# Stick-breaking attention layer with input norm, gating, output projection, final norm

A Trainium2 kernel in raw Bass, and a series of changes to it. Each change is traced through the code, then its result is given.

The kernel normalises x into split high and low parts in `hT`, then works through eight head pairs of 16 slots each; a prologue projects the first pair's k, v and q, and a tail finishes the last pair. PE projects weights into `proj_ps`, forms scores in `z_ps`, transposes the weights of the attention and multiplies them with the values; ACT evacuates projections into `stage` and applies the activation functions. DVE splits operands, scans and sums, while Pool forms low weight parts, the attention weights and the gated outputs. SP loads weights, moves key copies and passes gated outputs through DRAM, and a last loop multiplies by `w_out`, adds x and applies the final norm. Every order between engines comes from counting semaphores, each wait naming the count that its producer has then reached.

## The inputs

The reference program's inputs, by name, type and shape:

~~~text
x: float32 [1, 1024, 1024]
norm_g: float32 [1, 1024]
sb_w_in: float32 [1, 1024, 4096]
sb_w_out: float32 [1, 1024, 1024]
hg_w_in: float32 [0, 1024, 4096]
hg_lb_logits: float32 [1, 1024]
hg_norm_g: float32 [0, 1024]
hg_w_out: float32 [0, 1024, 1024]
m2_w_in: float32 [0, 1024, 6176]
m2_conv_w: float32 [0, 4, 4096]
m2_conv_b: float32 [0, 4096]
m2_dt_bias: float32 [0, 32]
m2_a_log: float32 [0, 32]
m2_d: float32 [0, 32]
m2_norm_g: float32 [0, 2048]
m2_w_out: float32 [0, 2048, 1024]
ret_w_in: float32 [0, 1024, 6144]
ret_w_out: float32 [0, 2048, 1024]
final_g: float32 [1024]
~~~

## The kernel

This version passes the check below. Parts that the changes do not touch are left out, as marked.

~~~python
from contextlib import ExitStack
import concourse.bass as bass
from concourse import mybir
ALU = mybir.AluOpType
ACT = mybir.ActivationFunctionType
F32 = mybir.dt.float32
F32R = mybir.dt.float32r
U8 = mybir.dt.uint8
P = 128
D = 1024
S = 1024
HEADS = 16
HD = D // HEADS
PAIRS = HEADS // 2
KB = D // P
HALF = 512
GQ = HALF // P
SLOTS = 16
EPS = 1e-6
SCALE = HD ** -0.5
UNITS0 = 3
T_PER_PAIR, AV_PER_PAIR = 26, 24
# ... lines 23 to 36 left out
STEADY, LAST = plan(True), plan(False)
FIRST_SKIPS = 8
def t_base(p):
    if isinstance(p, int) and p == PAIRS:
        return t_base(PAIRS - 1) + T_PER_PAIR - 2
    return T_PER_PAIR * p + (2 - FIRST_SKIPS)
def av_base(p):
    return AV_PER_PAIR * p - FIRST_SKIPS
def is_last(p):
    return isinstance(p, int) and p == PAIRS - 1
def is_tail(p):
    return isinstance(p, int) and p == PAIRS
def is_first(p):
    return isinstance(p, int) and p == 0
def wait(eng, sem, value):
    if not isinstance(value, int) or value > 0:
        eng.wait_ge(sem, value)
def units_at(p, s):
    if isinstance(p, int) and (p == 0 and s < 4 or p == PAIRS and s >= 4):
        return []
    return (LAST if isinstance(p, int) and p >= PAIRS - 1 else STEADY)[s][1]
def av_at(p, s):
    if s > 0:
        return units_at(p, s - 1)
    return [] if is_first(p) else [(-1, -1, 1, 0, GQ - 1)]
def v_t_at(p, s):
    return None if isinstance(p, int) and p >= PAIRS - 1 else STEADY[s][0]
def proj_slots(p):
    return range(SLOTS // 2) if is_last(p) else range(SLOTS)
def proj_part(p, s):
    if is_last(p):
        return s // 4, 2 * (s % 4), 2 * (s % 4) + 1
    return (s % 4) // 2, 4 * (s % 2), 4 * (s % 2) + 3
def kind_of(p, s):
    return "g" if is_last(p) else "kvqg"[s // 4]
def evac_at(p, s):
    if s % 2 or is_tail(p) or (is_first(p) and s == 0):
        return None
    number = 2 * UNITS0 + 8 * p + s // 2 - 1
    if s == 0:
        return "g", 1, number
    if is_last(p):
        return ("g", s // 4 - 1, 2 * UNITS0 + 8 * p + s // 4 - 1) if s in (4, 8) else None
    return kind_of(p, s - 1), ((s - 1) % 4) // 2, number
def gate_at(p, s):
    evac = evac_at(p, s)
    if not evac or evac[0] != "g":
        return None
    return evac[1], 2 * p - 1 if s == 0 else 2 * p + evac[1]
PROLOGUE = (("k", 0), ("v", 0), ("k", 1), ("v", 1), ("q", 0), ("q", 1))
X_ACT = [(3, 0), (3, 1), (6, 0), (7, 0), (6, 1), (7, 1)]
X_DVE = [(0, 0), (1, 0), (2, 0), (0, 1), (1, 1), (2, 1), (4, 0), (5, 0), (4, 1), (5, 1)]
X_SCALED = {piece: (of, at + 1) for of, pieces in enumerate((X_DVE, X_ACT)) for at, piece in enumerate(pieces)}
XT_BEHIND = 3
WARM_UP = 34
BANKS = 5
LAST_TILE = 2 * KB - 1
PIECES = (slice(0, HALF // 2), slice(HALF // 2, HALF))
ACT_COLS = 344
LAST_PIECES = (slice(ACT_COLS, 684), slice(684, S))
def pieces_of(n):
    return PIECES if n == LAST_TILE else (slice(0, HALF),)
PARTIAL_TILES = 3
ORDER = [*range(PARTIAL_TILES, KB), *range(PARTIAL_TILES), *range(KB, 2 * KB)]
EARLY = [(n, b) for n in [*range(PARTIAL_TILES), *ORDER[:BANKS]] for b in range(PAIRS - 1)]
EARLY_BY_SLOT = {(PAIRS - 1, s): n for s, n in zip(range(8, 16), (7, 3, 2, 2, 4, 3, 4, 3))}
EARLY_BY_SLOT |= {(PAIRS, s): 4 for s in range(5)}
X_COUNT = [sum(ORDER[m] >= PARTIAL_TILES for m in range(at % 4, at + 1, 4)) for at in range(2 * KB)]
PARTIAL_SLOTS = (8, 11, 13)
WO_RING = 4
WO_BY_SLOT = {1: (0,), 2: (1,), 3: (2,), 4: (3,), 5: (4,), 6: (5,), 7: (6,), 9: (7,)}
LATE_PRODUCT, LATE_HI, LATE_LO = 8, 9, 10
LATE_SIGMOID = 10
WO_TAIL = {1: (8, 9), 2: (10,), 3: (11,), 4: (12, 13)}
WO_AFTER = (14, 15)
LATE_GATES = {1: 0, 10: 4, 12: 8}
def z_offset(i):
    return 2 * P if P * (i + 1) == HALF + P else 0
def stick_breaking_layer(nc, x, norm_g, w_in, w_out, final_g, out):
    o_hi_dram = nc.dram_tensor("o_hi_scratch", [PAIRS, P, S], F32).ap()
    o_lo_dram = nc.dram_tensor("o_lo_scratch", [PAIRS, P, S], F32).ap()
    with ExitStack() as ctx:
        def sb(name, shape, dt=F32):
            return ctx.enter_context(nc.sbuf_tensor(name, shape, dt))
        def ps(name, shape, dt=F32):
            return ctx.enter_context(nc.psum_tensor(name, shape, dt))
        def sem(name):
            return ctx.enter_context(nc.semaphore(name))
# ... lines 125 to 143 left out
        with nc.sbuf_tensor("w_split", [P, 2, 2, KB, P], F32R) as w_split:
# ... lines 145 to 149 left out
        def x_piece(b, part):
            return x_blocks[b][:, part * HALF:(part + 1) * HALF]
        def q_of(par, hh):
            return arena[:, par, 0, hh * S:(hh + 1) * S]
        def k_of(par, hh, swapped):
            return arena[:, par, 2 if swapped else 1, hh * S:(hh + 1) * S]
        def v_of(par):
            return arena[:, par, 3, :].rearrange("p (b x d) -> p b x d", b=KB, x=4)
        def w_out_of(half, hl):
            return arena[:, half, 2 * hl:2 * hl + 2, :].rearrange("p a (b n) -> p (a b) n", n=HALF)
# ... lines 160 to 226 left out
        def wait_wo(eng, n):
            eng.wait_ge(wo_loaded[n % WO_RING], 16 * (n // WO_RING + 1))
            eng.wait_ge(z_ready, SLOTS * (PAIRS - 1 + n // KB))
        def wait_values(eng, n):
            if n % KB >= KB // 2:
                eng.wait_ge(av_done, AV_PER_PAIR * (PAIRS - 1 + n // KB))
        def wo_lo_part(engine, n):
            engine.tensor_tensor(w_out_of(n // KB, 1)[:, n % KB, :], wo_raw[:, n % WO_RING, :],
                                 w_out_of(n // KB, 0)[:, n % KB, :].bitcast(F32), ALU.subtract
                                 ).then_inc(wo_ready, 1)
        def home_of(n):
            return w_raw[:, n, :] if n < 2 else stage[:, n - 2, :]
        def squares_of(n, piece):
            column = n if piece == 0 else KB
            return ssq[:, column:column + 1]
        y_half = a_g[1][:, :, :].rearrange("p a (b n) -> p (a b) n", b=2)
        def y_of(n):
            return y_half[:, n, :] if n < KB else gate[:, (n % 2) * HALF:(n % 2 + 1) * HALF]
        def out_of(b):
            return [stage[:, 0, :], stage[:, 1, :]] if b % 2 else [oT[:, 0:HALF], oT[:, HALF:S]]
        last_out = stage[:, :, :].rearrange("p a n -> p (a n)")
        def split_of(p, half):
            if is_tail(p):
                cols = slice(half * HALF, (half + 1) * HALF)
                return hT[:, 0, PAIRS - 1, cols], hT[:, 1, PAIRS - 1, cols]
            return o_split[:, 0, :], o_split[:, 1, :]
        def load_x_block(eng, b):
            eng.dma_start(x_blocks[b], x[b * P:(b + 1) * P, :]).then_inc(x_loaded[b], 16)
# ... lines 255 to 266 left out
        def _(sp):
            wo_v = w_out.rearrange("(b p) n -> b p n", p=P)
            def load_w(n, half, buf, columns):
                wait(sp, w_ready, n - 1)
                sp.dma_start(w_raw[:, buf, :], w_in[bass.ds(columns, 1), half, :, :]
                             .rearrange("a p n -> (a p) n")).then_inc(w_loaded[buf], 16)
            def swap_k(p, par):
                sp.wait_ge(qk_split, 4 * p + 2)
                wait(sp, z_ready, SLOTS * p - SLOTS)
                for hh in range(2):
                    for to in range(2):
# ... lines 278 to 291 left out
            def slot(p, par, s):
                if s % 4 < 2 and not (isinstance(p, int) and p >= PAIRS - 1):
                    m = s // 4
                    columns = p + (2 * KB + 1, 1, 3 * KB, KB + 2)[m]
                    load_w(2 * (UNITS0 + 1 + m) + 8 * p + s % 4, s % 4, s % 4, columns)
                if s in (3, 7) and not is_first(p) and not is_tail(p):
                    half = s // 4
                    sp.wait_ge(o_lo, 2 * p - 1 + half)
                    for dram, hl in ((o_hi_dram, 0), (o_lo_dram, 1)):
                        sp.dma_start(dram[bass.ds(p - 1, 1), :, half * HALF:(half + 1) * HALF]
                                     .rearrange("a p n -> (a p) n"),
                                     o_split[:, hl, :].bitcast(F32)).then_inc(o_stored, 16)
                if s == 5 and not (isinstance(p, int) and p >= PAIRS - 1):
                    swap_k(p + 1, 1 - par)
# ... lines 306 to 318 left out
            def load_wo(n):
                if n == 0:
                    sp.wait_ge(proj_done, 2 * UNITS0 + 8 * (PAIRS - 1))
                wait(sp, wo_ready, n - WO_RING + 1)
                sp.dma_start(wo_raw[:, n % WO_RING, :], wo_v[n % KB, :, (n // KB) * HALF:(n // KB + 1) * HALF]
                             ).then_inc(wo_loaded[n % WO_RING], 16)
            def load_o(half, b):
                cols = slice(half * HALF, (half + 1) * HALF)
                for dram, hl in ((o_hi_dram, 0), (o_lo_dram, 1)):
                    sp.dma_start(hT[:, hl, b, cols].bitcast(F32), dram[b, :, cols]).then_inc(o_loaded[half][b], 16)
            def load_xs(n):
                if n < 2:
                    sp.wait_ge(w_ready, 2 * UNITS0 + 2 + 8 * (PAIRS - 1))
                else:
                    sp.wait_ge(gate_ready, 2 * PAIRS - 3 + n)
                sp.dma_start(home_of(n), x[n * P:(n + 1) * P, 0:HALF]).then_inc(xs_loaded[n], 16)
            for n in range(WO_RING + 1):
                load_wo(n)
            slot(PAIRS - 1, 1, 3)
            load_wo(5)
            sp.wait_ge(proj_done, 2 * UNITS0 + 8 * (PAIRS - 1) + 1)
            sp.wait_ge(o_stored, 64 * (PAIRS - 2))
            for b in range(3):
                load_o(0, b)
            load_wo(6)
            for b in range(3, PAIRS - 2):
                load_o(0, b)
            sp.wait_ge(o_stored, 64 * (PAIRS - 2) + 32)
            load_o(0, PAIRS - 2)
            load_xs(0)
            load_wo(7)
            load_xs(1)
            load_xs(2)
            slot(PAIRS - 1, 1, 7)
            sp.wait_ge(proj_done, 2 * UNITS0 + 8 * (PAIRS - 1) + 2)
            sp.wait_ge(o_stored, 64 * (PAIRS - 1))
            for b in range(PAIRS - 1):
                load_o(1, b)
            def load_x(n):
                wait(sp, y_sum, n - 3)
                if n == 0:
                    sp.wait_ge(t_done, t_base(PAIRS))
                if ORDER[n] < PARTIAL_TILES:
                    return
                b, nh = ORDER[n] % KB, ORDER[n] // KB
                sp.dma_start(a_g[0][:, n % 4, :], x[b * P:(b + 1) * P, nh * HALF:(nh + 1) * HALF]
                             ).then_inc(xr_loaded[n % 4], 16)
            for n in range(KB, KB + WO_RING):
                load_wo(n)
            sp.wait_ge(a_ready, SLOTS * PAIRS)
            sp.dma_start(rest[:, 1, 0:S], final_g.rearrange("(a n) -> a n", a=1).to_broadcast([P, S])
                         ).then_inc(fg_loaded, 16)
            for n in range(4):
                load_x(n)
            for n in range(KB + WO_RING, 2 * KB):
                load_wo(n)
            for n in range(4, 2 * KB):
                load_x(n)
            for piece, cols in enumerate(LAST_PIECES):
                sp.wait_ge(out_ready, KB + piece)
                sp.dma_start(out[S - P:S, cols], last_out[:, cols]).then_inc(stored[(KB - 1) % 2], 16)
        @block.tensor
        def _(pe):
            def project_pass(ring, bank, half, b, n):
                wl, hl = ((0, 0), (0, 1), (1, 0))[n]
                return nc.tensor.matmul(bank[:, :], w_split[:, ring, wl, b, :],
                                        hT[:, hl, b, half * HALF:(half + 1) * HALF],
                                        start=(b == 0 and n == 0), stop=(b == KB - 1 and n == 2))
            def project(ring, bank, half, b):
                for n in range(3):
                    mm = project_pass(ring, bank, half, b, n)
                return mm
            def transpose_v(t_index, t_bank, half_index, buf):
                pe.wait_ge(stage_ready, half_index + 1)
                wait(pe, t_lo, t_index - 1)
                for b in range(GQ):
                    last = nc.tensor.transpose(t_ps[t_bank][:, b * P:(b + 1) * P],
                                               stage[:, buf, b * P:(b + 1) * P], ident[:, :])
                last.then_inc(t_done, 1)
# ... lines 398 to 431 left out
            for h, (kind, half) in enumerate(PROLOGUE):
                unit = "kvq".index(kind)
                wait(pe, stage_ready, h - 1)
                if h == 0:
                    mm = project_first()
# ... lines 437 to 456 left out
            early = list(EARLY)
            def project_out(n, b, piece=0):
                nh, tokens = n // KB, slice((n % KB) * P, (n % KB + 1) * P)
                at = ORDER.index(n) + piece
# ... lines 461 to 470 left out
                if b == first:
                    if n == 0 and partial:
                        pe.wait_ge(stage_ready, 2 * UNITS0 + 8 * (PAIRS - 1) + 2)
                    elif partial or at == 0:
                        pe.wait_ge(partial_sum, n)
# ... lines 476 to 481 left out
                    mm = nc.tensor.matmul(bank[:, cols], hT[:, ol, b, tokens], w_out_of(nh, wl)[:, b, cols],
                                          start=(b == first and m == 0), stop=(b == last and m == 2))
                if partial and b == last:
                    mm.then_inc(partial_done, 1)
                return mm
            def scores(p, par, s):
                hh, i = s // 8, s % 8
                width = P * (i + 1)
                if s == 0:
                    pe.wait_ge(qk_split, 4 * p + (3 if is_first(p) else 4))
                    pe.wait_ge(k_swapped, 64 * p + 64)
                    if is_first(p):
                        pe.wait_ge(xt_lo, 2 * KB)
                if is_first(p) and s == GQ:
                    pe.wait_ge(qk_split, 4)
                wait(pe, beta_ready, SLOTS * p + s - 1)
                z, q, first = z_ps[s % 2], q_of(par, hh)[:, i * P:(i + 1) * P], z_offset(i)
                for c in range(0, first + width, HALF):
                    c0, c1 = max(c, first), min(c + HALF, first + max(width, 2 * P))
                    for swapped in (False, True):
                        mm = nc.tensor.matmul(z[:, c0:c1], q, k_of(par, hh, swapped)[:, c0 - first:c1 - first],
                                              start=not swapped, stop=swapped)
                mm.then_inc(z_ready, 1)
            def project_part(p, s):
                half, b0, b1 = proj_part(p, s)
                unit = 0 if is_last(p) else s // 4
                if half == 0:
                    pe.wait_ge(w_ready, 2 * UNITS0 + 8 * p + 2 * unit + b0 // 4 + 1)
                if b0 == 0:
                    pe.wait_ge(stage_ready, 2 * UNITS0 + 8 * p + 2 * unit + half - (is_first(p) and s == 0))
                for b in range(b0, b1 + 1):
                    mm = project((UNITS0 + unit) % 2, proj_ps, half, b)
                if b1 == KB - 1:
                    mm.then_inc(proj_done, 1)
            def slot(p, par, s):
                if not is_tail(p):
                    for block in {0: (s, s + 1), 1: ()}.get(s % 8, (s,)):
                        scores(p, par, block)
                if v_t_at(p, s) is not None:
                    t = v_t_at(p, s)
                    transpose_v(t_base(p) + t, t % 2, 2 * UNITS0 + 8 * p + 2 + (s == 8), int(s == 8))
                if not is_tail(p) and s in proj_slots(p):
                    project_part(p, s)
                if isinstance(p, int):
                    for _ in range(EARLY_BY_SLOT.get((p, s), 0)):
                        project_out(*early.pop(0))
                for t, av, ahh, grp, j in av_at(p, s):
                    apar = 1 - par if s < 5 else par
                    pe.wait_ge(t_lo, t_base(p) + t + 1)
                    if j == 0:
                        group = {1: -1, 5: 0, 9: 1, 13: 2}[s]
                        wait(pe, o_summed, 4 * p + group)
                    rel = max(0, j - GQ * grp)
                    for hl in range(2):
                        if rel == GQ - 1:
                            c, moving = HALF - 2 * P, aT_pad[:, hl, :]
                        else:
                            c = rel * P
                            moving = aT[:, av % 2, hl, c:HALF]
                        mm = nc.tensor.matmul(o_ps[:, c:HALF], v_of(apar)[:, j, 2 * ahh:2 * ahh + 2, :]
                                              .rearrange("p x d -> p (x d)"), moving,
                                              start=(j == 0 and hl == 0),
                                              stop=(j == GQ * (grp + 1) - 1 and hl == 1))
                    mm.then_inc(av_done, 1)
                for t, av, thh, grp, j in units_at(p, s):
                    wait(pe, t_lo, t_base(p) + t - 1)
                    if j == 0:
                        pe.wait_ge(a_ready, SLOTS * p + (0 if s < 4 else 4 * (s // 4)))
                    for i2 in range(max(0, j - GQ * grp), GQ):
                        last = nc.tensor.transpose(t_ps[t % 2][:, i2 * P:(i2 + 1) * P],
                                                   a_g[grp][:, i2, j * P:(j + 1) * P], ident[:, :])
                    last.then_inc(t_done, 1)
# ... lines 554 to 562 left out
        def _(act):
# ... lines 564 to 568 left out
            def root(cols, ready, count):
                act.wait_ge(ready, count)
                nc.scalar.activation(rstd[:, cols], ssq[:, cols], ACT.Abs_reciprocal_sqrt, scale=1.0 / D,
                                     bias=eps_col[:, :]).then_inc(root_ready, 1)
            nc.scalar.activation(newton[:, 0:1], eps_col[:, :], ACT.Abs_reciprocal_sqrt).then_inc(table_loaded, 1)
            def square_x(n, b):
                act.wait_ge(x_loaded[b], 16)
# ... lines 576 to 578 left out
            def hi_x(n):
                half, b = n // KB, n % KB
                act.wait_ge(xt_done, n + 1)
                nc.scalar.activation(hT[:, 0, b, half * HALF:(half + 1) * HALF], z_banks[n % 4][:, :],
                                     ACT.Copy, scale=g_col[:, b:b + 1]).then_inc(xt_hi, 1)
# ... lines 584 to 587 left out
            def scale_x(pieces):
                for b, part in pieces:
                    nc.scalar.activation(x_piece(b, part), x_piece(b, part), ACT.Copy, scale=rstd[:, b:b + 1]
                                         ).then_inc(x_scaled_act, 1)
# ... lines 592 to 602 left out
            def v_hi(par, half, t_index, t_bank):
                act.wait_ge(t_done, t_index + 1)
                nc.scalar.activation(v_of(par)[:, GQ * half:GQ * half + GQ, 0:4:3, :],
                                     t_ps[t_bank][:, :].rearrange("p (b x d) -> p b x d", b=GQ, x=2),
                                     ACT.Copy).then_inc(t_hi, 1)
            def to_stage(bank, h, buf):
                act.wait_ge(proj_done, h + 1)
                nc.scalar.activation(stage[:, buf, :], bank[:, :], ACT.Copy).then_inc(stage_ready, 1)
            for h, (kind, half) in enumerate(PROLOGUE):
                if h in (2, 4):
                    act.wait_ge(qk_split, h // 2)
                if h in (3, 5):
                    act.wait_ge(t_done, h // 2)
                to_stage((proj_ps, o_ps)[h % 2], h, h % 2)
                if h == 0:
                    for n in range(KB, 2 * KB):
                        hi_x(n)
                if h == 2:
                    nc.scalar.activation(newton[:, 0:1], eps_col[:, :], ACT.Sigmoid)
                if h in (3, 5):
                    v_hi(0, h // 2 - 1, h // 2 - 1, h // 2 - 1)
            def heads_hi(kind, par, half):
                cols = slice(half * HALF, (half + 1) * HALF)
                for hh in range(2):
                    rows = slice(HD * hh, HD * hh + HD)
                    to = q_of(par, hh) if kind == "q" else k_of(par, hh, False)
                    last = nc.scalar.activation(to[rows, cols], stage[rows, half, :], ACT.Copy)
                last.then_inc(qk_hi, 1)
            def split_hi_w(ring, part, unit):
                act.wait_ge(proj_done, 2 * unit - 2)
                act.wait_ge(w_loaded[part], 16 * unit + 16)
                nc.scalar.activation(w_split[:, ring, 0, 4 * part:4 * part + 4, :],
                                     w_raw[:, part, :].rearrange("p (b n) -> p b n", b=4), ACT.Copy
                                     ).then_inc(w_hi, 1)
            act.wait_ge(w_hi, 2 * UNITS0 + 2)
            def slot(p, par, s):
                evac = evac_at(p, s)
                if evac:
                    kind, half, h = evac
                    if kind == "g" and (s == 0 or not is_last(p)):
                        act.wait_ge(qk_split, 4 * p + (4 if s == 0 else 7 + half))
                    elif kind == "v":
                        act.wait_ge(qk_split, 4 * p + 5 + half)
                    elif kind == "q":
                        act.wait_ge(t_done, t_base(p) + STEADY[8 if half else 6][0] + 1)
                    elif is_first(p):
                        act.wait_ge(qk_split, 4)
                    else:
                        act.wait_ge(gate_ready, 2 * p - 1 + half)
                    to_stage(proj_ps, h, half)
                    if kind in "kq":
                        act.wait_ge(stage_ready, h + 1)
                        heads_hi(kind, 1 - par, half)
                gate_slot = {8: None, LATE_SIGMOID: 8}.get(s, s) if is_last(p) else s
                if gate_slot is not None and gate_at(p, gate_slot):
                    half, number = gate_at(p, gate_slot)
                    act.wait_ge(stage_ready, evac_at(p, gate_slot)[2] + 1)
                    wait(act, o_gated, number - 1)
                    nc.scalar.activation(gate[:, half * HALF:(half + 1) * HALF], stage[:, half, :],
                                         ACT.Sigmoid).then_inc(gate_sig, 1)
                if s % 4 == 1 and av_at(p, s - 1) and (not is_tail(p) or s < 9):
                    _, av, ohh, grp, _ = av_at(p, s - 1)[-1]
                    act.wait_ge(av_done, av_base(p) + av + 1)
                    if ohh == 0:
                        wait(act, o_lo, 2 * p - 1 + grp)
                    rows = slice(HD * ohh, HD * ohh + HD)
                    other = slice(HD - HD * ohh, 2 * HD - HD * ohh)
                    nc.scalar.activation(oT[rows, grp * HALF:(grp + 1) * HALF], o_ps[other, :],
                                         ACT.Copy).then_inc(o_shift, 1)
                for t, av, _, grp, j in (units_at(p, s - 1) if s else av_at(p, 0)):
                    rel = max(0, j - GQ * grp)
                    act.wait_ge(t_done, t_base(p) + t + 1)
                    wait(act, av_done, av_base(p) + av - 1)
                    to = aT_pad[:, 0, P:2 * P] if rel == GQ - 1 else aT[:, av % 2, 0, rel * P:HALF]
                    nc.scalar.activation(to, t_ps[t % 2][:, rel * P:HALF], ACT.Copy).then_inc(t_hi, 1)
                if s in (2, LATE_HI if is_last(p) else 6) and not is_first(p):
                    half = int(s > 2)
                    act.wait_ge(o_gated, 2 * p - 1 + half)
                    if not is_tail(p):
                        wait(act, o_stored, 64 * (p - 1) + 32 * half)
                    nc.scalar.activation(split_of(p, half)[0], oT[:, half * HALF:(half + 1) * HALF],
                                         ACT.Copy).then_inc(o_hi, 1)
                if is_tail(p):
                    return
                hh, i = s // 8, s % 8
                width, grp, first = P * (i + 1), i // GQ, z_offset(i)
# ... lines 689 to 705 left out
            for at, n in enumerate(ORDER):
                for piece, cols in enumerate(pieces_of(n)):
                    act.wait_ge(y_sum, at + piece + 1)
                    wait(act, y_squared, at + piece)
                    nc.scalar.activation(rest[:, 0, cols], y_of(n)[:, cols], ACT.Square,
                                         accum_out=squares_of(n, piece)).then_inc(y_squared, 1)
                if n >= KB:
                    b = n - KB
                    act.wait_ge(y_squared, at + piece + 1)
                    act.wait_ge(base_ready, b + 1 + piece)
                    nc.scalar.activation(rstd[:, b:b + 1], squares_of(n, piece), ACT.Abs_reciprocal_sqrt, scale=1.0 / D,
                                         bias=mean_sq[:, b:b + 1]).then_inc(root_ready, 1)
                    act.wait_ge(y_weighted, 2 * b + 1)
                    if b < KB - 1:
# ... lines 720 to 722 left out
                        act.wait_ge(out_ready_act, b + 1)
                        act.dma_start(out[b * P:(b + 1) * P, 0:HALF], out_of(b)[0]).then_inc(stored[b % 2], 16)
                        act.wait_ge(out_ready, b + 1)
                        act.dma_start(out[b * P:(b + 1) * P, HALF:S], out_of(b)[1]).then_inc(stored[b % 2], 16)
                        continue
                    act.wait_ge(root_ready, 2 + KB)
                    nc.scalar.activation(last_out[:, 0:ACT_COLS], last_out[:, 0:ACT_COLS], ACT.Copy,
                                         scale=rstd[:, b:b + 1]).then_inc(last_rough, 1)
                    act.wait_ge(last_rough, 1)
                    act.wait_ge(rstd_ready, 3 * (b + 2) + 2)
                    nc.scalar.activation(last_out[:, 0:ACT_COLS], last_out[:, 0:ACT_COLS], ACT.Copy,
                                         scale=newton[:, b:b + 1]).then_inc(out_ready_act, 1)
                    act.wait_ge(out_ready_act, KB)
                    act.dma_start(out[S - P:S, 0:ACT_COLS], last_out[:, 0:ACT_COLS]).then_inc(stored[b % 2], 16)
            for odd in range(2):
                act.wait_ge(stored[odd], 16 * (KB + odd))
        @block.vector
        def _(dve):
            def split_hi_w(ring, part):
                nc.vector.tensor_copy(w_split[:, ring, 0, 4 * part:4 * part + 4, :],
                                      w_raw[:, part, :].rearrange("p (b n) -> p b n", b=4)).then_inc(w_hi, 1)
            def rsqrt(cols, n):
                r, m, t = rstd[:, cols], mean_sq[:, cols], newton[:, cols]
                nc.vector.tensor_scalar(m, ssq[:, cols], 1.0 / D, EPS, ALU.mult, ALU.add).then_inc(mean_ready, 1)
                dve.wait_ge(root_ready, n + 1)
                dve.wait_ge(mean_ready, n + 1)
                nc.vector.tensor_tensor(t, r, r, ALU.mult).then_inc(rstd_ready, 1)
                dve.wait_ge(rstd_ready, 3 * n + 1)
                nc.vector.scalar_tensor_tensor(t, t, -0.5, m, ALU.mult, ALU.mult).then_inc(rstd_ready, 1)
                dve.wait_ge(rstd_ready, 3 * n + 2)
                nc.vector.scalar_tensor_tensor(r, t, 1.5, r, ALU.add, ALU.mult).then_inc(rstd_ready, 1)
                dve.wait_ge(rstd_ready, 3 * n + 3)
            nc.vector.memset(aT_pad[:, :, 0:P].bitcast(F32), 0.0)
# ... lines 756 to 762 left out
            def scale_x(pieces):
                for b, part in pieces:
                    nc.vector.tensor_scalar(x_piece(b, part), x_piece(b, part), rstd[:, b:b + 1], None,
                                            ALU.mult).then_inc(x_scaled, 1)
            def lo_x(n):
                half, b = n // KB, n % KB
# ... lines 769 to 773 left out
            def next_w(n):
                dve.wait_ge(w_loaded[n % 2], 16 * (n // 2 + 1))
                split_hi_w((n // 2) % 2, n % 2)
# ... lines 777 to 798 left out
            def heads_hi(kind, par, half, h, buf):
                dve.wait_ge(stage_ready, h + 1)
                cols = slice(half * HALF, (half + 1) * HALF)
                for hh in range(2):
                    rows = slice(HD * hh, HD * hh + HD)
                    to = q_of(par, hh) if kind == "q" else k_of(par, hh, False)
                    last = nc.vector.tensor_copy(to[rows, cols], stage[rows, buf, :])
                last.then_inc(qk_hi, 1)
            def heads_lo(kind, par, half, buf, count):
                dve.wait_ge(qk_hi, count)
                cols = slice(half * HALF, (half + 1) * HALF)
                for hh in range(2):
# ... lines 811 to 813 left out
                    last = nc.vector.tensor_tensor(to[other, cols], stage[rows, buf, :],
                                                   to[rows, cols].bitcast(F32), ALU.subtract)
                last.then_inc(qk_split, 1)
            def v_lo(par, half, t_index, t_bank):
                dve.wait_ge(t_hi, t_index + 1)
# ... lines 819 to 838 left out
            def wo_hi_part(n):
                wait_wo(dve, n)
                nc.vector.tensor_copy(w_out_of(n // KB, 0)[:, n % KB, :], wo_raw[:, n % WO_RING, :]).then_inc(wo_hi, 1)
            def gate_product(half, number):
                dve.wait_ge(gate_sig, number + 1)
                cols = slice(half * HALF, (half + 1) * HALF)
                nc.vector.tensor_tensor(gate[:, cols], stage[:, half, :], gate[:, cols], ALU.mult
                                        ).then_inc(gate_ready, 1)
            def out_lo(p, half):
                dve.wait_ge(o_hi, 2 * p - 1 + half)
# ... lines 849 to 851 left out
            def heads_out(p, s):
                if s % 4 == 1 and av_at(p, s - 1) and (not is_tail(p) or s < 9):
# ... lines 854 to 858 left out
                    nc.vector.tensor_tensor(oT[rows, cols], o_ps[rows, :], oT[rows, cols], ALU.add
                                            ).then_inc(o_summed, 1)
                for t, av, _, grp, j in (units_at(p, s - 1) if s else av_at(p, 0)):
                    rel = max(0, j - GQ * grp)
# ... lines 863 to 869 left out
            def slot(p, par, s):
                if is_last(p):
                    heads_out(p, s)
                evac = evac_at(p, s)
                if evac:
                    kind, half, h = evac
                    if kind in "kq":
                        heads_lo(kind, 1 - par, half, half, 4 * p + 5 + half + (2 if kind == "q" else 0))
                if gate_at(p, s) and not is_last(p):
                    gate_product(*gate_at(p, s))
                if not is_last(p):
                    heads_out(p, s)
                if s in (2, 6) and not is_first(p) and not (is_last(p) and s == 6):
                    out_lo(p, s // 4)
                if is_tail(p):
                    for n in WO_TAIL.get(s, ()):
                        wo_hi_part(n)
                    return
                width = P * (s % 8 + 1)
                span = rest[:, s % 2, S - 1:(S - 1 - width if width < S else None):-1]
                if is_first(p) and s == 0:
                    dve.wait_ge(restart_ready, 1)
                dve.wait_ge(rest_ready, SLOTS * p + s + 1)
                nc.vector.tensor_tensor_scan(span, span, restart[:, S - 1:(S - 1 - width if width < S else None):-1],
                                             0.0, ALU.mult, ALU.max).then_inc(scan_done, 1)
                if v_t_at(p, s) is not None:
                    t = v_t_at(p, s)
                    v_lo(1 - par, s // 8, t_base(p) + t, t % 2)
                if is_last(p) and s == LATE_LO:
                    out_lo(p, 1)
                if is_last(p) and s in LATE_GATES:
                    gate_product(*gate_at(p, LATE_GATES[s]))
                if is_last(p):
                    for n in WO_BY_SLOT.get(s, ()):
                        dve.wait_ge(wo_hi, n + 1)
                        wait_values(dve, n)
                        wo_lo_part(nc.vector, n)
                if is_last(p) and s in PARTIAL_SLOTS:
                    n = PARTIAL_SLOTS.index(s)
                    dve.wait_ge(partial_done, n + 1)
                    dve.wait_ge(xs_loaded[n], 16)
                    nc.vector.tensor_tensor(home_of(n), proj_ps[:, :], home_of(n), ALU.add
                                            ).then_inc(partial_sum, 1)
            over_pairs(dve, slot)
            def weigh(b, half, cols=slice(0, HALF), whole=True):
                mm = nc.vector.tensor_tensor(out_of(b)[half][:, cols], y_of(b + KB * half)[:, cols],
                                             rest[:, 1, half * HALF + cols.start:half * HALF + cols.stop], ALU.mult)
                if whole:
                    mm.then_inc(y_weighted, 1)
            for at, n in enumerate(ORDER):
# ... lines 920 to 922 left out
                if n >= KB:
                    if b == 0:
                        dve.wait_ge(fg_loaded, 16)
                    wait(dve, stored[b % 2], 32 * (b // 2))
                    dve.wait_ge(y_sum, at)
                    weigh(b, 0)
# ... lines 929 to 938 left out
                for piece, cols in enumerate(pieces_of(n)):
                    dve.wait_ge(y_done, at + piece + 1)
                    nc.vector.tensor_tensor(y_of(n)[:, cols], y_banks[(at + piece) % BANKS][:, cols],
                                            addend[:, cols], ALU.add).then_inc(y_sum, 1)
                    if n < KB:
                        continue
                    dve.wait_ge(y_sum, at + piece + 1)
                    weigh(b, 1, cols, piece + 1 == len(pieces_of(n)))
                    if n == LAST_TILE and piece == 0:
# ... lines 948 to 954 left out
                r, t, total = rstd[:, b:b + 1], newton[:, b:b + 1], ssq[:, b:b + 1]
                dve.wait_ge(y_squared, at + piece + 1)
                dve.wait_ge(base_ready, b + 1 + piece)
                nc.vector.scalar_tensor_tensor(total, squares_of(n, piece), 1.0 / D, mean_sq[:, b:b + 1],
                                               ALU.mult, ALU.add).then_inc(total_ready, 1)
                done = 3 * (b + 2)
                dve.wait_ge(root_ready, 2 + b + 1)
                dve.wait_ge(total_ready, b + 1)
                nc.vector.scalar_tensor_tensor(t, r, r, total, ALU.mult, ALU.mult).then_inc(rstd_ready, 1)
                dve.wait_ge(rstd_ready, done + 1)
                nc.vector.tensor_scalar(t, t, -0.5, 1.5, ALU.mult, ALU.add).then_inc(rstd_ready, 1)
                dve.wait_ge(rstd_ready, done + 2)
                dve.wait_ge(y_weighted, 2 * b + 2)
                if n == LAST_TILE:
                    for cols in LAST_PIECES:
                        nc.vector.tensor_scalar(last_out[:, cols], last_out[:, cols], r, t,
                                                ALU.mult, ALU.mult).then_inc(out_ready, 1)
                    continue
                nc.vector.tensor_tensor(r, r, t, ALU.mult).then_inc(rstd_ready, 1)
                dve.wait_ge(rstd_ready, done + 3)
                nc.vector.tensor_scalar(out_of(b)[1], out_of(b)[1], r, None, ALU.mult).then_inc(out_ready, 1)
        @block.gpsimd
        def _(pool):
            pool.dma_start(g_col[:, :], norm_g).then_inc(g_loaded, 16)
            nc.gpsimd.memset(ident[:, :], 0.0).then_inc(zeros_ready, 1)
            pool.wait_ge(zeros_ready, 1)
            nc.gpsimd.affine_select(out=ident[:, :], in_=ident[:, :], compare_op=ALU.not_equal, fill=1.0, base=0,
                                    pattern=[[-1, P]], channel_multiplier=1).then_inc(consts_ready, 1)
            nc.gpsimd.memset(restart[:, 0:S - P], 0)
            pool.wait_ge(consts_ready, 2)
            nc.gpsimd.tensor_copy(restart[:, S - P:S], ident[:, :]).then_inc(restart_ready, 1)
            def lo_w(n, ring, part):
                pool.wait_ge(w_hi, n + 1)
                to = w_split[:, ring, :, 4 * part:4 * part + 4, :]
                nc.gpsimd.tensor_tensor(to[:, 1], w_raw[:, part, :].rearrange("p (b n) -> p b n", b=4),
                                        to[:, 0].bitcast(F32), ALU.subtract).then_inc(w_ready, 1)
            for n in range(2 * UNITS0 + 2):
                if n == 0:
                    pool.wait_ge(x_scaled, 6)
                lo_w(n, (n // 2) % 2, n % 2)
            def wo_lo_late(n):
                pool.wait_ge(wo_hi, n + 1)
                wait_values(pool, n)
                wo_lo_part(nc.gpsimd, n)
            def out_product(p, half):
                pool.wait_ge(o_summed, 4 * p - 1 + half)
                pool.wait_ge(gate_ready, 2 * p - 1 + half)
                cols = slice(half * HALF, (half + 1) * HALF)
                nc.gpsimd.tensor_tensor(oT[:, cols], oT[:, cols], gate[:, cols], ALU.mult
                                        ).then_inc(o_gated, 1)
            def slot(p, par, s):
                if s in (1, 5) and not is_first(p) and not (is_last(p) and s == 5):
                    out_product(p, s // 4)
                if is_tail(p):
                    for n in WO_TAIL.get(s, ()):
                        if n < KB + KB // 2:
                            wo_lo_late(n)
                    return
                i = s % 8
                width = P * (i + 1)
                a = a_g[i // GQ][:, i % GQ, 0:width]
                if is_first(p) and s == 0:
                    pool.wait_ge(consts_ready, 2)
                pool.wait_ge(beta_ready, SLOTS * p + s + 1)
                pool.wait_ge(scan_done, SLOTS * p + s + 1)
                nc.gpsimd.tensor_tensor(a, a, rest[:, s % 2, S + 1 - width:S + 1], ALU.mult
                                        ).then_inc(a_ready, 1)
                if is_last(p) and s == LATE_PRODUCT:
                    out_product(p, 1)
                if s % 2 and not is_last(p):
                    part = s % 4 // 2
                    lo_w(2 * (UNITS0 + 4 * p + s // 4 + 1) + part, (UNITS0 + 1 + s // 4) % 2, part)
            over_pairs(pool, slot)
            for n in range(KB + KB // 2, 2 * KB):
                wo_lo_late(n)
def kernel(**inputs):
    import numpy as _np
    import concourse.bacc as _bacc
# ... lines 1033 to 1043 left out
    aps = {name: nc.dram_tensor(name, a.shape, F32, kind="ExternalInput").ap() for name, a in arrays.items()}
    out = nc.dram_tensor("out", [S, D], F32, kind="ExternalOutput").ap()
# ... lines 1046 to 1049 left out
~~~

## The check

Each version is built for the chip and then run in the instruction-level simulator with its race detector on. The run must end, and the outputs must be finite and agree with the reference within bounds. A version can fail by a data race (a PSUM bank conflict among them), a semaphore race, a deadlock, NaN or inf, wrong values, a read of memory that it has not written, or a refusal by the build. The simulator fills memory that was never written with NaN and refuses most reads of bytes that still belong to an earlier tile.

## Change 1, to the kernel above

~~~diff
--- before.py
+++ after.py
@@ -514,13 +514,16 @@
                 if b1 == KB - 1:
                     mm.then_inc(proj_done, 1)
             def slot(p, par, s):
+                q_late = is_first(p) and s == 0
+                if q_late:
+                    project_part(p, s)
                 if not is_tail(p):
                     for block in {0: (s, s + 1), 1: ()}.get(s % 8, (s,)):
                         scores(p, par, block)
                 if v_t_at(p, s) is not None:
                     t = v_t_at(p, s)
                     transpose_v(t_base(p) + t, t % 2, 2 * UNITS0 + 8 * p + 2 + (s == 8), int(s == 8))
-                if not is_tail(p) and s in proj_slots(p):
+                if not is_tail(p) and s in proj_slots(p) and not q_late:
                     project_part(p, s)
                 if isinstance(p, int):
                     for _ in range(EARLY_BY_SLOT.get((p, s), 0)):
~~~

In slot 0 of the first pair, the tensor engine now issues `project_part` before `scores` instead of after it. Two things are to be checked: whether the `stage_ready` and `w_ready` waits in `project_part` alone protect `proj_ps` and `w_split` when no wait of `scores` precedes them, and whether every semaphore count those waits need is reached without the scores of slot 0 having been issued.

`project_part(0, 0)` covers `half` 0, blocks 0 to 3, and multiplies ring 1 of `w_split` into `proj_ps` after waiting for `w_ready` >= 7 and `stage_ready` >= 5. The prologue alternates `(proj_ps, o_ps)[h % 2]`, so its last result in `proj_ps` is h = 4, and ACT's copy of that one is the fifth increment of `stage_ready`. Pool's `lo_w(6, 1, 0)` raises `w_ready` to 7 and waited for `w_hi` >= 7 first, so both parts of these blocks stand in ring 1. Half 0 of `hT` has already fed the prologue's projections. Both waits suffice alone.

ACT's copy h = 4 needs `proj_done` 5 and `qk_split` 2, which are prologue counts. Pool runs eight `lo_w` calls before `over_pairs`, and `act.wait_ge(w_hi, 2 * UNITS0 + 2)` stands before ACT's first slot, the consumer of the scores. Only `scores` raises `z_ready`, and neither chain waits for it.

`scores` then keeps its own waits, and ACT still waits for `qk_split` 4 before `heads_hi` touches `qk_hi`.

Verdict: it passes the check.

Result: the version passed the check.

## Change 2, to the kernel above

~~~diff
--- before.py
+++ after.py
@@ -105,11 +105,10 @@
 PARTIAL_SLOTS = (8, 11, 13)
 WO_RING = 4
 WO_BY_SLOT = {1: (0,), 2: (1,), 3: (2,), 4: (3,), 5: (4,), 6: (5,), 7: (6,), 9: (7,)}
-LATE_PRODUCT, LATE_HI, LATE_LO = 8, 9, 10
-LATE_SIGMOID = 10
+LATE_LO = 8
 WO_TAIL = {1: (8, 9), 2: (10,), 3: (11,), 4: (12, 13)}
 WO_AFTER = (14, 15)
-LATE_GATES = {1: 0, 10: 4, 12: 8}
+LATE_GATES = {1: 0, 10: 4, 11: 8}
 def z_offset(i):
     return 2 * P if P * (i + 1) == HALF + P else 0
 def stick_breaking_layer(nc, x, norm_g, w_in, w_out, final_g, out):
@@ -348,12 +347,13 @@
             load_xs(0)
             load_wo(7)
             load_xs(1)
-            load_xs(2)
             slot(PAIRS - 1, 1, 7)
             sp.wait_ge(proj_done, 2 * UNITS0 + 8 * (PAIRS - 1) + 2)
             sp.wait_ge(o_stored, 64 * (PAIRS - 1))
             for b in range(PAIRS - 1):
                 load_o(1, b)
+                if b == 3:
+                    load_xs(2)
             def load_x(n):
                 wait(sp, y_sum, n - 3)
                 if n == 0:
@@ -653,10 +653,9 @@
                     if kind in "kq":
                         act.wait_ge(stage_ready, h + 1)
                         heads_hi(kind, 1 - par, half)
-                gate_slot = {8: None, LATE_SIGMOID: 8}.get(s, s) if is_last(p) else s
-                if gate_slot is not None and gate_at(p, gate_slot):
-                    half, number = gate_at(p, gate_slot)
-                    act.wait_ge(stage_ready, evac_at(p, gate_slot)[2] + 1)
+                if gate_at(p, s):
+                    half, number = gate_at(p, s)
+                    act.wait_ge(stage_ready, evac[2] + 1)
                     wait(act, o_gated, number - 1)
                     nc.scalar.activation(gate[:, half * HALF:(half + 1) * HALF], stage[:, half, :],
                                          ACT.Sigmoid).then_inc(gate_sig, 1)
@@ -675,8 +674,8 @@
                     wait(act, av_done, av_base(p) + av - 1)
                     to = aT_pad[:, 0, P:2 * P] if rel == GQ - 1 else aT[:, av % 2, 0, rel * P:HALF]
                     nc.scalar.activation(to, t_ps[t % 2][:, rel * P:HALF], ACT.Copy).then_inc(t_hi, 1)
-                if s in (2, LATE_HI if is_last(p) else 6) and not is_first(p):
-                    half = int(s > 2)
+                if s in (2, 6) and not is_first(p):
+                    half = s // 4
                     act.wait_ge(o_gated, 2 * p - 1 + half)
                     if not is_tail(p):
                         wait(act, o_stored, 64 * (p - 1) + 32 * half)
@@ -735,7 +734,7 @@
                     act.wait_ge(out_ready_act, KB)
                     act.dma_start(out[S - P:S, 0:ACT_COLS], last_out[:, 0:ACT_COLS]).then_inc(stored[b % 2], 16)
             for odd in range(2):
-                act.wait_ge(stored[odd], 16 * (KB + odd))
+                act.wait_ge(stored[odd], 16 * KB)
         @block.vector
         def _(dve):
             def split_hi_w(ring, part):
@@ -966,9 +965,8 @@
                 dve.wait_ge(rstd_ready, done + 2)
                 dve.wait_ge(y_weighted, 2 * b + 2)
                 if n == LAST_TILE:
-                    for cols in LAST_PIECES:
-                        nc.vector.tensor_scalar(last_out[:, cols], last_out[:, cols], r, t,
-                                                ALU.mult, ALU.mult).then_inc(out_ready, 1)
+                    nc.vector.tensor_scalar(last_out[:, ACT_COLS:S], last_out[:, ACT_COLS:S], r, t,
+                                            ALU.mult, ALU.mult).then_inc(out_ready, 1)
                     continue
                 nc.vector.tensor_tensor(r, r, t, ALU.mult).then_inc(rstd_ready, 1)
                 dve.wait_ge(rstd_ready, done + 3)
@@ -996,15 +994,14 @@
                 pool.wait_ge(wo_hi, n + 1)
                 wait_values(pool, n)
                 wo_lo_part(nc.gpsimd, n)
-            def out_product(p, half):
-                pool.wait_ge(o_summed, 4 * p - 1 + half)
-                pool.wait_ge(gate_ready, 2 * p - 1 + half)
-                cols = slice(half * HALF, (half + 1) * HALF)
-                nc.gpsimd.tensor_tensor(oT[:, cols], oT[:, cols], gate[:, cols], ALU.mult
-                                        ).then_inc(o_gated, 1)
             def slot(p, par, s):
-                if s in (1, 5) and not is_first(p) and not (is_last(p) and s == 5):
-                    out_product(p, s // 4)
+                if s in (1, 5) and not is_first(p):
+                    half = s // 4
+                    pool.wait_ge(o_summed, 4 * p - 1 + half)
+                    pool.wait_ge(gate_ready, 2 * p - 1 + half)
+                    cols = slice(half * HALF, (half + 1) * HALF)
+                    nc.gpsimd.tensor_tensor(oT[:, cols], oT[:, cols], gate[:, cols], ALU.mult
+                                            ).then_inc(o_gated, 1)
                 if is_tail(p):
                     for n in WO_TAIL.get(s, ()):
                         if n < KB + KB // 2:
@@ -1019,8 +1016,6 @@
                 pool.wait_ge(scan_done, SLOTS * p + s + 1)
                 nc.gpsimd.tensor_tensor(a, a, rest[:, s % 2, S + 1 - width:S + 1], ALU.mult
                                         ).then_inc(a_ready, 1)
-                if is_last(p) and s == LATE_PRODUCT:
-                    out_product(p, 1)
                 if s % 2 and not is_last(p):
                     part = s % 4 // 2
                     lo_w(2 * (UNITS0 + 4 * p + s // 4 + 1) + part, (UNITS0 + 1 + s // 4) % 2, part)
~~~

The last pair's second-half output steps move to earlier slots, `load_xs(2)` moves later, and DVE scales the last tile's share in one instruction. Two things are to be checked: whether ACT's Sigmoid in slot 8 overwrites its half of `gate` only after the product counted by `o_gated` has read it, and whether DVE's increments of `out_ready` reach every count that SP's `LAST_PIECES` loop awaits.

In slot 8 of pair 7, `gate_at(7, 8)` gives half 1 and number 15, so ACT waits for `o_gated` >= 14 before the Sigmoid writes `gate` half 1. Pool makes two products per pair from pair 1 on: slot 1 of pair 7 is the 13th, and slot 5, which reads half 1, is the 14th. That product waits for `gate_ready` 14, reached in DVE's slot 1, and for `o_summed` 28, so it needs nothing from slot 8. The overwrite is ordered after the read.

`out_ready` is raised by DVE once for each of b = 0 to 6, which gives 7, and once by the new `tensor_scalar` over `last_out[:, ACT_COLS:S]`, which gives 8. `LAST_PIECES` still has two entries, so SP waits for `KB + piece`, that is 8 and then 9.

The first wait passes and columns 344 to 683 are stored. `stored[1]` then holds 96 + 16 + 16 = 128, which satisfies ACT's `16 * KB`. DVE has no further increment of `out_ready`, so SP waits for 9 for ever, columns 684 to 1023 are never stored, and the program cannot end.

Verdict: it deadlocks.

Result: the version deadlocked.

~~~text
DeadlockException: Deadlock detected!
simulate(): machine quiescent with 5 timeline(s) still parked — deadlock:
  The program has branches, so an instruction said to be still to come may never run.
  Core 0: SP is stuck at I-479 (DMACopy, kernel.py:379): out_ready (Sem183) is 8 and must be >= 9. Everything found on this core that adds to it has run; DVE I-5861 (TensorScalarPtr, kernel.py:968) is the last in program order.
  Core 0: ACT is stuck at I-6342 (EventSemaphore): barrier_Pool_Activation_PE_DVE_SP_release (Sem97) is 0 and must be >= 1. PL I-6351 (EventSemaphore) would add 4, but comes 1 instruction after I-6350, where PL is stuck.
[cut]
~~~

## Change 3, to the kernel above

~~~diff
--- before.py
+++ after.py
@@ -105,11 +105,10 @@
 PARTIAL_SLOTS = (8, 11, 13)
 WO_RING = 4
 WO_BY_SLOT = {1: (0,), 2: (1,), 3: (2,), 4: (3,), 5: (4,), 6: (5,), 7: (6,), 9: (7,)}
-LATE_PRODUCT, LATE_HI, LATE_LO = 8, 9, 10
-LATE_SIGMOID = 10
+LATE_LO = 8
 WO_TAIL = {1: (8, 9), 2: (10,), 3: (11,), 4: (12, 13)}
 WO_AFTER = (14, 15)
-LATE_GATES = {1: 0, 10: 4, 12: 8}
+LATE_GATES = {1: 0, 10: 4, 11: 8}
 def z_offset(i):
     return 2 * P if P * (i + 1) == HALF + P else 0
 def stick_breaking_layer(nc, x, norm_g, w_in, w_out, final_g, out):
@@ -348,12 +347,13 @@
             load_xs(0)
             load_wo(7)
             load_xs(1)
-            load_xs(2)
             slot(PAIRS - 1, 1, 7)
             sp.wait_ge(proj_done, 2 * UNITS0 + 8 * (PAIRS - 1) + 2)
             sp.wait_ge(o_stored, 64 * (PAIRS - 1))
             for b in range(PAIRS - 1):
                 load_o(1, b)
+                if b == 3:
+                    load_xs(2)
             def load_x(n):
                 wait(sp, y_sum, n - 3)
                 if n == 0:
@@ -653,10 +653,9 @@
                     if kind in "kq":
                         act.wait_ge(stage_ready, h + 1)
                         heads_hi(kind, 1 - par, half)
-                gate_slot = {8: None, LATE_SIGMOID: 8}.get(s, s) if is_last(p) else s
-                if gate_slot is not None and gate_at(p, gate_slot):
-                    half, number = gate_at(p, gate_slot)
-                    act.wait_ge(stage_ready, evac_at(p, gate_slot)[2] + 1)
+                if gate_at(p, s):
+                    half, number = gate_at(p, s)
+                    act.wait_ge(stage_ready, evac[2] + 1)
                     wait(act, o_gated, number - 1)
                     nc.scalar.activation(gate[:, half * HALF:(half + 1) * HALF], stage[:, half, :],
                                          ACT.Sigmoid).then_inc(gate_sig, 1)
@@ -675,8 +674,8 @@
                     wait(act, av_done, av_base(p) + av - 1)
                     to = aT_pad[:, 0, P:2 * P] if rel == GQ - 1 else aT[:, av % 2, 0, rel * P:HALF]
                     nc.scalar.activation(to, t_ps[t % 2][:, rel * P:HALF], ACT.Copy).then_inc(t_hi, 1)
-                if s in (2, LATE_HI if is_last(p) else 6) and not is_first(p):
-                    half = int(s > 2)
+                if s in (2, 6) and not is_first(p):
+                    half = s // 4
                     act.wait_ge(o_gated, 2 * p - 1 + half)
                     if not is_tail(p):
                         wait(act, o_stored, 64 * (p - 1) + 32 * half)
@@ -996,15 +995,14 @@
                 pool.wait_ge(wo_hi, n + 1)
                 wait_values(pool, n)
                 wo_lo_part(nc.gpsimd, n)
-            def out_product(p, half):
-                pool.wait_ge(o_summed, 4 * p - 1 + half)
-                pool.wait_ge(gate_ready, 2 * p - 1 + half)
-                cols = slice(half * HALF, (half + 1) * HALF)
-                nc.gpsimd.tensor_tensor(oT[:, cols], oT[:, cols], gate[:, cols], ALU.mult
-                                        ).then_inc(o_gated, 1)
             def slot(p, par, s):
-                if s in (1, 5) and not is_first(p) and not (is_last(p) and s == 5):
-                    out_product(p, s // 4)
+                if s in (1, 5) and not is_first(p):
+                    half = s // 4
+                    pool.wait_ge(o_summed, 4 * p - 1 + half)
+                    pool.wait_ge(gate_ready, 2 * p - 1 + half)
+                    cols = slice(half * HALF, (half + 1) * HALF)
+                    nc.gpsimd.tensor_tensor(oT[:, cols], oT[:, cols], gate[:, cols], ALU.mult
+                                            ).then_inc(o_gated, 1)
                 if is_tail(p):
                     for n in WO_TAIL.get(s, ()):
                         if n < KB + KB // 2:
@@ -1019,8 +1017,6 @@
                 pool.wait_ge(scan_done, SLOTS * p + s + 1)
                 nc.gpsimd.tensor_tensor(a, a, rest[:, s % 2, S + 1 - width:S + 1], ALU.mult
                                         ).then_inc(a_ready, 1)
-                if is_last(p) and s == LATE_PRODUCT:
-                    out_product(p, 1)
                 if s % 2 and not is_last(p):
                     part = s % 4 // 2
                     lo_w(2 * (UNITS0 + 4 * p + s // 4 + 1) + part, (UNITS0 + 1 + s // 4) % 2, part)
~~~

The last pair's second-half gate, product and split steps return to the usual slots or move earlier, and `load_xs(2)` moves between the `load_o(1, b)` loads. Two things are to be checked: whether the waits on `o_summed`, `o_gated`, `o_hi`, `o_lo` and `o_stored` form no cycle in the new order, and whether `load_xs(2)` overwrites `stage` only after its last reader and still feeds DVE's slot 13.

In pair 7, DVE's slot 5 brings `o_summed` to 28 and its slot 1 brings `gate_ready` to 14; Pool's slot 5 waits for these and raises `o_gated` to 14. ACT's slot 6 needs that and `o_stored` 416, which is 384 plus the two stores of SP's slot 3 behind `o_lo` 13 from DVE's slot 2. ACT then raises `o_hi` to 14, DVE's `out_lo` in slot 8 raises `o_lo` to 14, and SP's slot 7 stores and waits for `o_stored` 448. ACT's Sigmoid in slot 8 waits for `o_gated` 14, made in slot 5. Each of these waits on Pool, ACT and DVE looks to the same or an earlier slot. SP's slot 7 follows a later one, DVE's slot 8, but SP issues before it every load that is used up to there, so no cycle closes.

`load_xs(2)` writes `stage[:, 0, :]` after `gate_ready` 15. That count is `gate_product` number 14 in DVE's slot 10, the last reader of half 0, and it follows the Sigmoid's read through `gate_sig` 15.

Before it SP issues `load_o(1, 0)` to `load_o(1, 3)`. The early output tiles of slots 8 to 15 are n = 0 to 3, whose tokens lie in half 0, so DVE reaches slot 10 without half 1, and slot 13 finds `xs_loaded[2]` at 16.

Verdict: it passes the check.

Result: the version passed the check.

## Change 4, on top of change 3

~~~diff
--- before.py
+++ after.py
@@ -93,7 +93,6 @@
 LAST_TILE = 2 * KB - 1
 PIECES = (slice(0, HALF // 2), slice(HALF // 2, HALF))
 ACT_COLS = 344
-LAST_PIECES = (slice(ACT_COLS, 684), slice(684, S))
 def pieces_of(n):
     return PIECES if n == LAST_TILE else (slice(0, HALF),)
 PARTIAL_TILES = 3
@@ -374,9 +373,8 @@
                 load_wo(n)
             for n in range(4, 2 * KB):
                 load_x(n)
-            for piece, cols in enumerate(LAST_PIECES):
-                sp.wait_ge(out_ready, KB + piece)
-                sp.dma_start(out[S - P:S, cols], last_out[:, cols]).then_inc(stored[(KB - 1) % 2], 16)
+            sp.wait_ge(out_ready, KB)
+            sp.dma_start(out[S - P:S, ACT_COLS:S], last_out[:, ACT_COLS:S]).then_inc(stored[(KB - 1) % 2], 16)
         @block.tensor
         def _(pe):
             def project_pass(ring, bank, half, b, n):
@@ -488,12 +486,10 @@
                 hh, i = s // 8, s % 8
                 width = P * (i + 1)
                 if s == 0:
-                    pe.wait_ge(qk_split, 4 * p + (3 if is_first(p) else 4))
+                    pe.wait_ge(qk_split, 4 * p + 4)
                     pe.wait_ge(k_swapped, 64 * p + 64)
                     if is_first(p):
                         pe.wait_ge(xt_lo, 2 * KB)
-                if is_first(p) and s == GQ:
-                    pe.wait_ge(qk_split, 4)
                 wait(pe, beta_ready, SLOTS * p + s - 1)
                 z, q, first = z_ps[s % 2], q_of(par, hh)[:, i * P:(i + 1) * P], z_offset(i)
                 for c in range(0, first + width, HALF):
@@ -514,13 +510,16 @@
                 if b1 == KB - 1:
                     mm.then_inc(proj_done, 1)
             def slot(p, par, s):
+                q_late = is_first(p) and s == 0
+                if q_late:
+                    project_part(p, s)
                 if not is_tail(p):
                     for block in {0: (s, s + 1), 1: ()}.get(s % 8, (s,)):
                         scores(p, par, block)
                 if v_t_at(p, s) is not None:
                     t = v_t_at(p, s)
                     transpose_v(t_base(p) + t, t % 2, 2 * UNITS0 + 8 * p + 2 + (s == 8), int(s == 8))
-                if not is_tail(p) and s in proj_slots(p):
+                if not is_tail(p) and s in proj_slots(p) and not q_late:
                     project_part(p, s)
                 if isinstance(p, int):
                     for _ in range(EARLY_BY_SLOT.get((p, s), 0)):
@@ -617,8 +616,6 @@
                 if h == 0:
                     for n in range(KB, 2 * KB):
                         hi_x(n)
-                if h == 2:
-                    nc.scalar.activation(newton[:, 0:1], eps_col[:, :], ACT.Sigmoid)
                 if h in (3, 5):
                     v_hi(0, h // 2 - 1, h // 2 - 1, h // 2 - 1)
             def heads_hi(kind, par, half):
@@ -734,7 +731,7 @@
                     act.wait_ge(out_ready_act, KB)
                     act.dma_start(out[S - P:S, 0:ACT_COLS], last_out[:, 0:ACT_COLS]).then_inc(stored[b % 2], 16)
             for odd in range(2):
-                act.wait_ge(stored[odd], 16 * (KB + odd))
+                act.wait_ge(stored[odd], 16 * KB)
         @block.vector
         def _(dve):
             def split_hi_w(ring, part):
@@ -965,9 +962,8 @@
                 dve.wait_ge(rstd_ready, done + 2)
                 dve.wait_ge(y_weighted, 2 * b + 2)
                 if n == LAST_TILE:
-                    for cols in LAST_PIECES:
-                        nc.vector.tensor_scalar(last_out[:, cols], last_out[:, cols], r, t,
-                                                ALU.mult, ALU.mult).then_inc(out_ready, 1)
+                    nc.vector.tensor_scalar(last_out[:, ACT_COLS:S], last_out[:, ACT_COLS:S], r, t,
+                                            ALU.mult, ALU.mult).then_inc(out_ready, 1)
                     continue
                 nc.vector.tensor_tensor(r, r, t, ALU.mult).then_inc(rstd_ready, 1)
                 dve.wait_ge(rstd_ready, done + 3)
~~~

The last tile's DVE share becomes one instruction and one store, the first `project_part` precedes `scores`, `scores` waits for all of `qk_split` at once, and a prologue Sigmoid goes. Two things are to be checked: whether the waits on `out_ready` and `stored` equal the increments now made, and whether `project_part` issued first finds `proj_ps` evacuated and `w_split` ready by its own waits.

DVE raises `out_ready` once for each of b = 0 to 6 and once in the new `tensor_scalar`, 8 in all; SP now waits for `KB` = 8 and stores columns 344 to 1023 in one DMA. `stored[0]` gets two stores for each of b = 0, 2, 4, 6, that is 128. `stored[1]` gets 96 from b = 1, 3, 5, then 16 from ACT's last store and 16 from SP's, again 128. ACT's final waits of `16 * KB` equal both sums, and no store is left uncounted.

`project_part(0, 0)` waits for `stage_ready` 5, ACT's copy of h = 4, which is the last prologue projection in `proj_ps`, since h = 5 lies in `o_ps`. It waits for `w_ready` 7, Pool's low part of blocks 0 to 3 in ring 1, itself behind `w_hi` 7. Both counts are prologue work, and Pool's eight `lo_w` calls precede its slots, so neither needs a score.

`scores` at s = 0 now asks for `qk_split` 4, which covers all query columns and replaces the wait at `GQ`. ACT keeps its wait for `qk_split` 4, so `qk_hi` stays ordered. The dropped Sigmoid wrote only `newton[:, 0:1]`, which DVE rewrites for b = 0.

Verdict: it passes the check.

Result: the version passed the check.

## Change 5, on top of change 4

~~~diff
--- before.py
+++ after.py
@@ -490,6 +490,8 @@
                     pe.wait_ge(k_swapped, 64 * p + 64)
                     if is_first(p):
                         pe.wait_ge(xt_lo, 2 * KB)
+                if is_first(p) and s == GQ:
+                    pe.wait_ge(qk_split, 4)
                 wait(pe, beta_ready, SLOTS * p + s - 1)
                 z, q, first = z_ps[s % 2], q_of(par, hh)[:, i * P:(i + 1) * P], z_offset(i)
                 for c in range(0, first + width, HALF):
@@ -510,16 +512,13 @@
                 if b1 == KB - 1:
                     mm.then_inc(proj_done, 1)
             def slot(p, par, s):
-                q_late = is_first(p) and s == 0
-                if q_late:
-                    project_part(p, s)
                 if not is_tail(p):
                     for block in {0: (s, s + 1), 1: ()}.get(s % 8, (s,)):
                         scores(p, par, block)
                 if v_t_at(p, s) is not None:
                     t = v_t_at(p, s)
                     transpose_v(t_base(p) + t, t % 2, 2 * UNITS0 + 8 * p + 2 + (s == 8), int(s == 8))
-                if not is_tail(p) and s in proj_slots(p) and not q_late:
+                if not is_tail(p) and s in proj_slots(p):
                     project_part(p, s)
                 if isinstance(p, int):
                     for _ in range(EARLY_BY_SLOT.get((p, s), 0)):
@@ -616,6 +615,8 @@
                 if h == 0:
                     for n in range(KB, 2 * KB):
                         hi_x(n)
+                if h == 2:
+                    nc.scalar.activation(newton[:, 0:1], eps_col[:, :], ACT.Sigmoid)
                 if h in (3, 5):
                     v_hi(0, h // 2 - 1, h // 2 - 1, h // 2 - 1)
             def heads_hi(kind, par, half):
@@ -643,7 +644,7 @@
                     elif kind == "q":
                         act.wait_ge(t_done, t_base(p) + STEADY[8 if half else 6][0] + 1)
                     elif is_first(p):
-                        act.wait_ge(qk_split, 4)
+                        act.wait_ge(qk_split, 3 + half)
                     else:
                         act.wait_ge(gate_ready, 2 * p - 1 + half)
                     to_stage(proj_ps, h, half)
~~~

The first `project_part` returns behind `scores`, the prologue Sigmoid and a `qk_split` wait at `s == GQ` return, and ACT's first-pair evacuation waits for `3 + half`. Two things are to be checked: whether `project_part`'s `stage_ready` wait still protects `proj_ps` in the restored order, and whether ACT's increment of `qk_hi` in `heads_hi` is ordered after DVE's prologue increments, by its own wait or through `proj_done`.

`project_part(0, 0)` now follows `scores(0)` and `scores(1)`, and waits for `w_ready` 7 and `stage_ready` 5. The fifth `stage_ready` is ACT's copy of h = 4, the last prologue result in `proj_ps`; h = 5 went to `o_ps`. The scores write `z_ps` only. `proj_ps` is free when the new group starts, and the scores ahead of it wait for `qk_split` 4, `k_swapped` 64 and `xt_lo` 16, all prologue counts.

In slot 2 ACT evacuates h = 6, half 0, into `stage[:, 0, :]`. Its own wait is now `qk_split` >= 3, which covers `heads_lo` of the first query half, the earlier reader of that buffer. The next wait, in `to_stage`, is `proj_done` >= 7, which PE raises in `project_part(0, 1)`.

PE issues that behind `scores(0)`, which still waits for `4 * p + 4` = 4. The fourth `qk_split` comes from DVE's fourth `heads_lo`, itself behind the wait for `qk_hi` >= 4. The chain from that wait through `qk_split` 4 and `proj_done` 7 places ACT's fifth `qk_hi` after it. Half 1 waits for 4 directly, and the added wait at `GQ` is already met.

Verdict: it passes the check.

Result: the version passed the check.
